# A change to a kernel

A Trainium2 kernel in raw Bass. Each change is traced through the code before it is run; then its result is given, and at the end why.

## The inputs

From the reference program:

~~~python
D_MODEL = 1024
BATCH = 1
SEQ = 256
DEPTH = 2
GRID_W = 64
CTX_LEN = 256
HEAD_DIM = 64
MIX_WIDTH = D_MODEL
A_HEADS = 6
A_KV = 2
A_WINDOW = 128
A_BLOCK = 128
B_HEADS = 4
B_KV = 2
B_BLOCK = 128
C_HEADS = 6
NA_KH = 8
NA_KW = 16
D_FF = 2816
ROPE_THETA = 10000.0
EPS = 1e-6
N_MOD = 9
NEG = -1e30
KV_WIDTHS = (A_KV, A_KV, B_KV, B_KV, C_HEADS, C_HEADS)
W_IN_COLS = MIX_WIDTH + sum(KV_WIDTHS) * HEAD_DIM
DEPTH_2 = 1
RWKV_HEADS = 8
RWKV_HEAD_DIM = 64
RWKV_DIM = RWKV_HEADS * RWKV_HEAD_DIM
RWKV_W_LORA = 64
RWKV_A_LORA = 64
RWKV_G_LORA = 128
RWKV_GN_EPS = 64e-5
MLA_HEADS = 8
MLA_Q_LORA = 256
MLA_KV_LORA = 128
MLA_NOPE_DIM = 64
MLA_ROPE_DIM = 32
MLA_V_DIM = 64
MLA_DIM = MLA_HEADS * MLA_V_DIM
ROPE_BASE = 10000.0
DIFF_HEADS = 4
DIFF_QK_DIM = 64
DIFF_V_DIM = 2 * DIFF_QK_DIM
DIFF_DIM = DIFF_HEADS * DIFF_V_DIM
REL_BUCKETS = 32
REL_MAX_DISTANCE = 128
CONV_WIDTH = 3
N_BRANCHES = 3
Q_BLOCK = 128
NORM_EPS = 1e-6
MLA_COLS = MLA_Q_LORA + MLA_KV_LORA + MLA_ROPE_DIM
def setup_inputs(seed=0):
    out = dict(first_inputs(seed))
    for name, value in second_inputs(seed + 1).items():
        if name != "x":
            out[name + "_2"] = value
    return out
def setup_inputs(seed=0):
    import zlib
    import numpy as np
    out = dict(_drawn_inputs(seed))
    spreads = {}
    factors = {'norm_ffn1': 8.0,
     'norm_mix': 8.0,
     'q_norm_glob': 8.0,
     'k_norm_glob': 8.0,
     'sink_win': 8.0,
     'rpb_nbr': 8.0,
     'norm_ffn2': 8.0,
     'b_gate_2': 2.699,
     'rwkv_w2_2': 38.654,
     'rwkv_a0_2': 5.447,
     'rwkv_k_k_2': 22.506,
     'rwkv_k_a_2': 3.374,
     'rwkv_ln_w_2': 16.006,
     'rwkv_ln_b_2': 36.051,
     'mla_q_norm_2': 8.0,
     'mla_kv_norm_2': 7.249,
     'diff_subln_2': 12.447,
     'ffn_conv_b_2': 13.861,
     'norm_ffn_2': 5.307}
    for name, (base, spread) in spreads.items():
        noise = np.random.default_rng([zlib.crc32(name.encode()), seed]).standard_normal(out[name].shape)
        drawn = base * np.exp(spread * noise) if base else spread * noise
        out[name] = jnp.asarray(drawn.astype(out[name].dtype))
    for name, factor in factors.items():
        out[name] = (out[name] * factor).astype(out[name].dtype)
    return out
~~~

## The kernel

This version passes the check below. Parts that the changes do not touch are left out, as marked.

~~~python
import numpy as np
import concourse.bass as bass
from concourse import mybir
from concourse.alu_op_type import AluOpType as ALU
F32 = mybir.dt.float32
F32R = mybir.dt.float32r
I32 = mybir.dt.int32
ACT = mybir.ActivationFunctionType
AX = mybir.AxisListType
P = 128
D = 1024
KC = D // P
S = 256
T = 2 * S
FF = 2816
FC = FF // P
L1 = 2
HD = 64
NMOD = 9
EPS = 1e-6
NEG = -1e30
SLAB = KC * 2 * P
NBR_ROWS = 4
NBR_COLS = 64
NBR_DR = 2 * NBR_ROWS - 1
# ... lines 26 to 54 left out
def q_columns():
    base = {"win": 0, "glob": 6 * HD, "nbr": 10 * HD}
    cols = []
# ... lines 58 to 72 left out
class Columns:
    def __init__(self):
        self.at, self.n = {}, 0
# ... lines 76 to 78 left out
def vector_columns():
    v = Columns()
    for l in range(L1):
        v.add(("b_ada", l), NMOD * KC)
    for l in range(L1):
# ... lines 84 to 86 left out
        v.add(("k_gain", l), 1)
        v.add(("sink", l), 6)
    v.add("norm_final", KC)
# ... lines 90 to 95 stand in the diff
        v.add(n, 4)
    v.add("mla_q_norm", 2)
    v.add("mla_kv_norm", 1)
    v.add("subln", 1)
    v.add("norm_ffn_2", KC)
    for j in range(3):
        v.add(("conv_w", j), 2 * FC)
    v.add("conv_b", 2 * FC)
# ... lines 104 to 107 left out
VC = vector_columns()
# ... lines 109 to 122 left out
    c.kept = c.n
# ... lines 124 to 134 left out
def constants():
    t = np.zeros((P, CC.n), np.float32)
    def put(name, a):
        a = np.asarray(a, np.float32)
        t[:, CC.at[name]:CC.at[name] + a.shape[1]] = a
    p = np.arange(P)
    put("ident", np.eye(P))
    put("ones", np.ones((P, P)))
    put("half_ones", (p[:, None] // 64 == p[None, :] // 64))
    put("swap", (p[:, None] == (p[None, :] ^ 32)))
    put("fold", np.stack([(p == 32 * q + s) for q in range(4) for s in range(2)], 1))
    tok = np.arange(S)
    inv = (np.float32(10000.0) ** (-np.arange(16, dtype=np.float32) / np.float32(16))).astype(np.float32)
    ang = np.concatenate([(tok // 64).astype(np.float32)[:, None] * inv,
                          (tok % 64).astype(np.float32)[:, None] * inv], 1)
    put("cos", np.cos(ang).T[p % 32])
    put("sin", np.sin(ang).T[p % 32] * np.where(p % 64 < 32, -1.0, 1.0)[:, None])
    q = np.arange(2 * P).reshape(2, P)
    m = np.where(np.abs(q[:, :, None] - tok[None, None, :]) <= 128, 0.0, NEG)
    put("win_mask", m.transpose(1, 0, 2).reshape(P, 2 * S))
    c = p % 64
    start = np.clip(c - 8, 0, NBR_COLS - 16)[:, None]
    kc = np.arange(NBR_COLS)[None, :]
    put("nbr_mask", np.where((kc >= start) & (kc < start + 16), 0.0, NEG))
    put("causal", np.where(p[:, None] >= p[None, :], 0.0, NEG))
    s, tt = (p % CH)[:, None], np.arange(CH)[None, :]
    lev = [(tt // (2 << n) == s // (2 << n)) & (tt // (1 << n) > s // (1 << n)) for n in range(6)]
    put("level", np.concatenate(lev, 1))
    put("strict", s < tt)
    put("incl", s <= tt)
    put("ident64", s == tt)
    put("eps", np.full((P, 1), EPS))
    put("eps_squared", np.full((P, 1), EPS * EPS))
    put("eps64", np.full((P, 1), HD * EPS))
    put("gn_eps", np.full((P, 1), 64e-5))
    put("sub_eps", np.full((P, 1), 1e-5))
    inv2 = (np.float32(10000.0) ** (-np.arange(0, MR, 2, dtype=np.float32) / np.float32(MR))).astype(np.float32)
    put("inv_freq", inv2[p % 16][:, None])
    put("rope_sign", np.where(p % 32 < 16, -1.0, 1.0)[:, None])
    return t
def bucket_starts():
    n = np.arange(0, 256)
    nf = np.maximum(n, 1).astype(np.float32)
    large = 16 + (np.log(nf / np.float32(16)) / np.float32(np.log(8.0)) * 16).astype(np.int32)
# ... lines 179 to 196 stand in the diff
    at = L1 * ADA_PANELS * P * ADA_TILES * P
    g, j = 0, ADA_FIRST
    for p in out:
# ... lines 200 to 206 stand in the diff
PHASE = {p.name: p for p in PHASES}
def panel_array(name, inp):
    def tiles(w, cols=None):
        w = np.asarray(w)
        if cols is not None:
            w = w[:, cols]
        k, n = w.shape
        return w.reshape(k // P, P, n // P, P).transpose(2, 1, 0, 3)
    def pairs(t):
        n, p, k, c = t.shape
        return t.reshape(n // 2, 2, p, k, c).transpose(0, 2, 1, 3, 4).reshape(n // 2, p, 2 * k, c)
    def wide(w, cols, width):
        w = np.asarray(w)[:, cols]
        n = w.shape[1] // width
        t = w.reshape(KC, P, n, width).transpose(2, 1, 0, 3)
# ... lines 222 to 229 stand in the diff
    if kind in ("down1", "down2"):
        t = tiles(inp[f"w_ffn{kind[4]}_down"][l])
        return t.reshape(KC, P, 2, 11, P).transpose(0, 2, 1, 3, 4).reshape(16, P, 11, P)
    if kind == "in":
        of = dict(zip("qkv", (q_columns(),) + kv_columns()))
        return pairs(tiles(inp["w_in"][l], sum([of[x][P * c:P * c + P] for x, c in IN_TILES], [])))
    if kind == "out":
        t = tiles(np.asarray(inp["w_out"][l])[q_columns(), :])[:, :, ATT, :]
# ... lines 238 to 264 left out
def lay_out(inp):
    stream = np.empty(STREAM_SIZE, np.float32)
    for l in range(L1):
        a = panel_array(("ada", l), inp)
        stream[l * a.size:(l + 1) * a.size].reshape(a.shape)[...] = a
    for p in PHASES:
        a = panel_array(p.name, inp)
# ... lines 272 to 277 stand in the diff
    def put_rows(name, v):
        v = np.asarray(v).reshape(1, -1)
        vec[:, VC.at[name]:VC.at[name] + v.shape[1]] = v
    for l in range(L1):
        put(("b_ada", l), inp["b_ada"][l])
        for n in ("norm_ffn1", "norm_mix", "norm_ffn2"):
            put((n, l), inp[n][l])
        put(("q_gain", l), inp["q_norm_glob"][l], 2)
# ... lines 286 to 300 left out
    def fm(x):
        x = np.asarray(x)
        return x.T.reshape(-1, P, x.shape[0]).transpose(1, 0, 2)
    uq = np.asarray(inp["mla_w_uq_2"][0]).reshape(2, P, MH, MN + MR).transpose(1, 0, 2, 3)
    half = MR // 2
    uq = np.concatenate([uq, uq[..., MN + half:], uq[..., MN:MN + half]], 3)
    ukv = np.asarray(inp["mla_w_ukv_2"][0]).reshape(P, MH, 2, MN).transpose(0, 2, 1, 3)
    small = np.concatenate([
        uq.reshape(P, -1), ukv.reshape(P, -1),
        np.concatenate([np.asarray(inp["rwkv_w2_2"][0]), np.asarray(inp["rwkv_a2_2"][0])], 0),
# ... lines 311 to 317 stand in the diff
        "pos_row": np.ascontiguousarray(np.broadcast_to(pos, (P, S))),
        "pos_col": np.ascontiguousarray(pos.reshape(2, P).T),
    }
# ... lines 321 to 324 left out
class Engine:
    def __init__(self, nc, queue, name):
        self.q, self.sem, self.n, self.seen = queue, nc.alloc_semaphore(name), 0, {}
    def after(self, *marks):
        for m in marks:
            if m is None:
                continue
            if isinstance(m, list):
                self.after(*m)
                continue
            sem, value = m
            if self.seen.get(sem.name, 0) < value:
                self.q.wait_ge(sem, value)
                self.seen[sem.name] = value
    def do(self, instruction):
        self.n += 1
        instruction.then_inc(self.sem, 1)
        return (self.sem, self.n)
    def last(self):
        return (self.sem, self.n) if self.n else None
class Count:
    def __init__(self, base, step=0, reg=None):
        self.base, self.step, self.reg = base, step, reg
    def plus(self, n):
        v = self.base + n
        return v if self.reg is None else self.reg * self.step + v
    def of(self, table):
        v = table[self.base]
        return v if self.reg is None else self.reg * (table[self.base + self.step] - v) + v
    def static(self):
        return self.reg is None
    def times(self, n):
        return Count(self.base * n, self.step * n, self.reg)
class Stream:
    def __init__(self, nc, e, source, buffers):
        self.nc, self.e, self.source = nc, e, source
        self.raw, self.hi, self.lo = buffers
        self.s_raw = [nc.alloc_semaphore(f"panel_loaded_{i}") for i in range(2)]
        self.s_hi = nc.alloc_semaphore("weights_hi_done")
        self.s_lo = nc.alloc_semaphore("weights_lo_done")
        self.s_ada = nc.alloc_semaphore("ada_panel_multiplied")
        self.s_pe = nc.alloc_semaphore("panel_multiplied")
# ... lines 367 to 373 stand in the diff
            self.there.setdefault(kind, []).append(count[slot])
            self.before.setdefault(kind, []).append(held[slot])
            held[slot] = (self.s_ada if kind == "ada" else self.s_lo, n + 1)
        self.s_first = [nc.alloc_semaphore(f"first_ada_panel_loaded_{j}") for j in range(ADA_FIRST)]
        for kind in (self.slot, self.there, self.before):
# ... lines 379 to 387 stand in the diff
        before = self.before[kind][n.base]
        if before is not None:
            values = [b[1] if b else None for b in self.before[kind]]
            sp.wait_ge(before[0], n.of(values))
        at = k.times(size).plus(offset)
        sp.dma_start(self.raw[slot][:, 0:tiles * P], self.source[bass.ds(at, size)].rearrange("(p n) -> p n", p=P))\
            .then_inc(self.s_raw[slot], 16)
    def load_first(self, j, dst):
        size = P * ADA_TILES * P
# ... lines 397 to 421 stand in the diff
        a, v = self.e.A.q, self.e.V.q
        s = Count(ph.first + j.base, j.step, j.reg)
        raw, to, n = self.raw[self.slot["own"][s.base]], s.base % 2, ph.tiles * P
        a.wait_ge(self.s_raw[self.slot["own"][s.base]], s.of(self.there["own"]))
        if not s.static() or s.base >= 2:
            a.wait_ge(self.s_pe, s.plus(-1))
        a.activation(self.hi[to][:, 0:n], raw[:, 0:n], ACT.Copy).then_inc(self.s_hi, 1)
# ... lines 429 to 431 left out
    def split_piece(self, ph, k, piece):
        a, v = self.e.A, self.e.V
        g = ph.first + k
        slot, to, half = self.slot["own"][g], g % 2, ph.tiles * P // 2
        cols = slice(half * (piece // 2), half * (piece // 2) + half)
        if piece == 0:
            a.q.wait_ge(self.s_raw[slot], self.there["own"][g])
            if g >= 2:
                a.q.wait_ge(self.s_pe, g - 1)
            self.first_half = a.do(a.q.activation(self.hi[to][:, cols], self.raw[slot][:, cols], ACT.Copy))
        elif piece == 2:
            a.q.activation(self.hi[to][:, cols], self.raw[slot][:, cols], ACT.Copy).then_inc(self.s_hi, 1)
# ... lines 444 to 455 left out
    def split_hi(self, ph, k, i):
        a, g, cols = self.e.A, ph.first + k, self.quarter(ph, i)
        slot, to = self.slot["own"][g], g % 2
        if i == 0:
            a.q.wait_ge(self.s_raw[slot], self.there["own"][g])
            a.q.wait_ge(self.s_pe, g - 1)
# ... lines 462 to 467 left out
    def split_lo(self, ph, k, i):
        v, g, cols = self.e.V, ph.first + k, self.quarter(ph, i)
        slot, to = self.slot["own"][g], g % 2
# ... lines 471 to 478 left out
    def run(self, name, multiply, evacuate, finish=None, ppg=1, loop=True, second=None, third=None, early=False, ahead=False):
        ph = PHASE[name]
        k = PHASES.index(ph)
        after = PHASES[k + 1] if k + 1 < len(PHASES) else None
# ... lines 483 to 486 left out
        def group(m):
# ... lines 488 to 494 left out
            lag = not m.static() or m.base >= 1
# ... lines 496 to 501 left out
            for part in range(ppg):
                nxt = Count(m.base * ppg + part + 1, m.step * ppg, m.reg)
                if nxt.static() and nxt.base == 1 and early:
                    pass
                elif not nxt.static() or nxt.base < ph.n:
                    self.split(ph, nxt)
# ... lines 508 to 526 stand in the diff
                                                  mybir.EngineType.DVE]) as i:
                for u in range(body):
                    group(Count(2 + u, body, i))
            for m in range(2 + body * rounds, n_groups):
# ... lines 531 to 535 left out
        done = Count(ph.first + ph.n)
        if second:
            second(Count(m - 1), (g0 + m - 1) % 2)
            third(Count(m - 1), (g0 + m - 1) % 2)
        if ahead:
# ... lines 541 to 548 stand in the diff
        if finish:
            finish(Count(m), (g0 + m) % 2, Count(g0 + m))
        self.groups += n_groups
def build(nc, ins, out):
    class e:
        pass
    e.T = Engine(nc, nc.tensor, "pe_done")
    e.A = Engine(nc, nc.scalar, "act_done")
    e.V = Engine(nc, nc.vector, "dve_done")
    e.G = Engine(nc, nc.gpsimd, "pool_done")
# ... lines 559 to 565 stand in the diff
    wlo = [sb(f"wlo{i}", [P, SLAB], F32R) for i in range(2)]
    H_AT = (nc.sbuf_base + 31) // 32 * 32
    h = sb("h", [P, KC, T])
    u_hi = sb("u_hi", [P, KC, T], F32R)
    u_lo = sb("u_lo", [P, KC, T], F32R)
    gates = nc.alloc_sbuf_tensor_at("gates", [P, 3 * KC, T], F32, offset=H_AT)[:, :, S:T]
    sil = [sb(f"sil{i}", [P, T]) for i in range(2)]
    prod = [sb(f"prod{i}", [P, T]) for i in range(2)]
    ssq = sb("ssq", [P, T])
    mod = sb("mod", [P, 2, L1 * NMOD * KC])
    mod_a = sb("mod_a", [P, L1, 3, 2, KC])
    mod_g = sb("mod_g", [P, L1, 3, 2, KC])
    arena_size = FC * T * 4 * 2
    ARENA_AT = (nc.sbuf_base + 31) // 32 * 32
    sb("arena", [P, arena_size // 4])
    bank_pairs = [nc.alloc_psum_tensor(f"bank{i}", [P, 1024], F32) for i in range(4)]
    banks = [bank_pairs[i // 2][:, 512 * (i % 2):512 * (i % 2) + 512] for i in range(8)]
    tables = [None, CC.kept]
    def cst(name, width=P, k=0):
        o = CC.at[name] + k
        if o >= CC.kept:
            return tables[0][:, o - tables[1]:o - tables[1] + width]
# ... lines 588 to 593 stand in the diff
            self.at = 0
        def new(self, name, shape, dt=F32):
            size = int(np.prod(shape[1:])) * 4
            t = nc.alloc_sbuf_tensor_at(name, shape, dt, offset=ARENA_AT + self.at)
            self.at += (size + 31) // 32 * 32
            assert self.at <= arena_size, (name, self.at, arena_size)
            return t
    s_vec, s_const, s_tok = [nc.alloc_semaphore(n) for n in ("vectors_loaded", "constants_loaded", "tokens_loaded")]
    st = Stream(nc, e, ins["stream"], (raw, whi, wlo))
    ar = Arena()
    first_ada = [ar.new(f"first_ada{j}", [P, SLAB]) for j in range(ADA_FIRST)]
    sp = nc.sync
    sp.dma_start(vec[:, :], ins["vec"]).then_inc(s_vec, 16)
    for j in range(2):
        st.load_first(j, first_ada[j][:, :])
    sp.dma_start(h[:, :, :], ins["tokens"]).then_inc(s_tok, 16)
    sp.dma_start(const[:, :], ins["const"][:, 0:CC.kept]).then_inc(s_const, 16)
    for j in range(2, 6):
        st.load_first(j, first_ada[j][:, :])
    st.load("own", Count(0), Count(0), PHASES[0].offset, PHASES[0].tiles)
# ... lines 614 to 619 stand in the diff
    pool = e.G
# ... lines 621 to 627 stand in the diff
            o = (l * 6 + hh) * NBR_DR
            pool.q.dma_start(stage[o:o + NBR_DR, pad:pad + RPB_W],
                             ins["rpb"][l, hh, 7 - (NBR_ROWS - 1):7 + NBR_ROWS, :]).then_inc(s_rpb, 16)
            n_rpb += 16
    pool.q.wait_ge(s_rpb, n_rpb)
    copies = skew[0:NBR_COLS * rows * SKEW].rearrange("(c r n) -> r c n", c=NBR_COLS, r=rows)
    source = stage[:, :].rearrange("r (o n) -> r o n", o=1)
    for i in range(8):
        pool.after((st.s_ada, ADA_FIRST + 2 + i))
        pool.q.dma_start(copies[:, 8 * i:8 * i + 8, :], source.to_broadcast([rows, 8, SKEW])).then_inc(s_rpb, 16)
# ... lines 638 to 645 left out
    s_row = nc.alloc_semaphore("mod_rows_copied")
    s_fold = nc.alloc_semaphore("mod_rows_folded")
    s_mod = nc.alloc_semaphore("mod_biased")
# ... lines 649 to 651 left out
    ada_done = [0]
    def ada_fold(x):
        pe.q.wait_ge(s_row, x.plus(1))
        if not x.static() or x.base >= 1:
            pe.q.wait_ge(s_mod, x.plus(0))
        for c in range(2):
            r = pe.q.matmul(banks[7][:, 8 * c:8 * c + 8], row[:, c * P:(c + 1) * P], cst("fold", 8), start=True, stop=True)
        r.then_inc(s_fold, 1)
        dve.q.wait_ge(s_fold, x.plus(1))
        at_ = x.times(KC).plus(0)
        bias = vec[:, bass.ds(at_ + VC.at[("b_ada", 0)], KC)].rearrange("p (o q c) -> p o q c", o=1, c=2)
# ... lines 663 to 675 stand in the diff
            for q in range(4):
                r = pe.q.matmul(banks[6][32 * q:32 * q + 32, 0:256], csil[:, 2 * k + i, :],
                                weights[:, i * D + q * 256:i * D + q * 256 + 256],
                                start=(k == 0 and i == 0), stop=(k == ADA_PART - 1 and i == 1))
        r.then_inc(st.s_ada, 1)
        if k == ADA_PART - 1:
            dve.q.wait_ge(st.s_ada, j.plus(1))
            if not x.static() or x.base >= 1:
                dve.q.wait_ge(s_fold, x.plus(0))
            dve.q.tensor_copy(row, banks[6][:, 0:256]).then_inc(s_row, 1)
    def ada_last(j):
        if (j + 1) % ADA_PART == 0:
            ada_fold(Count((j + 1) // ADA_PART - 1))
        ada_done[0] = (j + 1) // ADA_PART
    def ada_panels_first(start, end):
        pe.after((s_vec, 16), c_ready)
        for j in range(start, end):
            pe.q.wait_ge(st.s_first[j], 16)
            if j == ADA_PART:
# ... lines 695 to 714 stand in the diff
        dve.after(mods_ready[0])
    s_sq = nc.alloc_semaphore("square_done")
    s_ss = nc.alloc_semaphore("square_added")
# ... lines 718 to 720 left out
    def add_square(c, n, count=None, weighted=None):
# ... lines 722 to 737 left out
    def last_squares(n, marks, count=None, weighted=None, then=None):
# ... lines 739 to 744 left out
        for part, mark in enumerate(marks):
# ... lines 746 to 758 left out
    def norm_scale(n, twice=False, then=None):
# ... lines 760 to 775 left out
        for x in parts:
            pe.after(*(squared if x == 1 and twice else [squared[x]]))
            act.after(pe.do(sums(x, tmp, False, True)))
            r = act.do(act.q.activation(inv[:, x, :], banks[4 + x][:, 0:2], ACT.Sqrt, scale=1.0 / D,
                                        bias=cst("eps_squared" if x == 1 and twice else "eps", 1)))
# ... lines 781 to 801 left out
    def norm(streams, coeff, then, twice=False, rd=None):
        rd = rd or norm_scale(streams * S, twice, then)
        scale_bank = [banks[5 if twice else 4], banks[5]]
        ph = PHASE[then] if then else None
# ... lines 806 to 831 left out
        def narrow_hi(g, par, marks):
            done = []
            for i, (c, s) in enumerate(g):
                act.after(marks[i], free[par])
                B = coeff(c, s)[1]
                done.append(act.do(act.q.activation(u_hi[columns(c, s)], sil[par][:, i * S:i * S + S], ACT.Identity,
                                                    bias=B if B is not None else 0.0)))
            return done
        def narrow_lo(g, par, done):
            for i, (c, s) in enumerate(g):
                dve.after(done[i])
                B = coeff(c, s)[1]
# ... lines 844 to 847 left out
        def wide_hi(g, par, marks):
            act.after(marks[0], free[par])
            for i, (c, s) in enumerate(g):
                A, B = coeff(c, s)
# ... lines 852 to 860 left out
        before = None
        for x, g in enumerate(groups):
# ... lines 863 to 868 left out
            before = (narrow_lo if slim else wide_lo, g, par, done)
# ... lines 870 to 885 left out
    def pair_products(par, slot, x, n, ready=None):
# ... lines 887 to 898 left out
    def tile_of(slot, t, width=P):
# ... lines 900 to 903 left out
    s_sil = nc.alloc_semaphore("gate_activated")
    s_hh = nc.alloc_semaphore("hidden_hi_done")
    s_hl = nc.alloc_semaphore("hidden_lo_done")
# ... lines 907 to 922 left out
    def gate_up(name, n, ready, x, hidden):
        h0 = hidden_count[0]
        first = [ready]
        def multiply(par, part, slot):
            return pair_products(par, slot, x, n, first.pop() if first else None)
        def evacuate(m, par, G, done):
            k = Count(h0 + m.base, m.step, m.reg)
            act.q.wait_ge(st.s_pe, at(done))
            if not G.static() or G.base >= 2:
                act.q.wait_ge(st.s_ev, G.plus(-1))
            act.q.activation(sil[par][:, 0:n], banks[2 * par][:, 0:n], ACT.Silu).then_inc(s_sil, 1)
# ... lines 934 to 938 left out
        st.run(name, multiply, evacuate, finish_hidden(n, hidden, h0), early=name != ("up1", 0), ahead=True)
        hidden_count[0] += FC
    def down(name, n, gates, hidden, then, weight=None):
# ... lines 942 to 952 left out
        def evacuate(m, par, G, done):
            dve.q.wait_ge(st.s_pe, at(done))
# ... lines 955 to 963 left out
        st.run(name, multiply, evacuate, ppg=2, early=True)
# ... lines 965 to 994 left out
    step = top.new("bucket_step", [P, 3 * P])
# ... lines 996 to 998 left out
    top.at = arena_size - MAP_BYTES
    prow = top.new("pos_row", [P, S], I32)
    def bias_map():
        s_pos = nc.alloc_semaphore("positions_loaded")
# ... lines 1003 to 1009 stand in the diff
        z = pool.do(pool.q.tensor_tensor(steps[:, :, 1:NBUCKET], table[:, :, 1:NBUCKET], table[:, :, 0:NBUCKET - 1],
                                     ALU.subtract))
        for qt in range(2):
# ... lines 1013 to 1032 left out
    ada_last(ADA_FIRST - 1)
    mod_scales(0, 0)
    for l in range(L1):
        last = l == L1 - 1
        ready = norm(2, mod_coeff(l, 0), ("up1", l)) if l else norm(2, mod_coeff(l, 0), None, rd=first_scale)
        gate_up(("up1", l), T, ready, u, hidden)
        if l == 0:
# ... lines 1040 to 1049 stand in the diff
        ar = Arena()
        q_at = ARENA_AT + ar.at
        qT = ar.new(f"qT{l}", [P, QCHUNKS, qn])
        k_at = ARENA_AT + ar.at
        kT = ar.new(f"kT{l}", [P, KCHUNKS, T])
        vt = ar.new(f"v{l}", [P, 4, 5 * P])
        tab = ar.new(f"tables{l}", [P, CC.at["causal"] - CC.kept])
# ... lines 1057 to 1067 left out
        s_tab = nc.alloc_semaphore(f"tables_loaded{l}")
        pool.q.dma_start(tab[:, :], ins["const"][:, CC.kept:CC.at["causal"]]).then_inc(s_tab, 16)
        tab_ready = (s_tab, 16)
        s_nbr = nc.alloc_semaphore(f"nbr_bias_loaded{l}")
# ... lines 1072 to 1076 left out
        for half in range(2):
            for hh in range(6):
                o = (l * 6 + hh) * NBR_DR * SKEW + NBR_COLS - 1
                src = skew[o:o + NBR_COLS * pitch].rearrange("(c n) -> c n", n=pitch)[:, 0:NBR_DR * SKEW]
                src = src.rearrange("c (r j) -> c r j", j=SKEW)[:, :, 0:NBR_COLS]
                dst = nbr[64 * half:64 * half + 64, hh, half:half + NBR_DR, :]
                pool.q.dma_start(dst, src).then_inc(s_nbr, 16)
# ... lines 1084 to 1089 stand in the diff
        rms = sb(f"rms{l}", [P, 24])
        half_cols = cst("half_ones").rearrange("p (a b) -> p a b", b=64)[:, :, 0]
        squares = {("q", 3): prod[0], ("q", 4): prod[1], ("k", 1): sil[0]}
        spread = sil[1]
        v_feat, rope_tmp = diag, prod[0][:, 0:S]
        at_tile = {x: i for i, x in enumerate(IN_TILES)}
        in_first, out_first = PHASE[("in", l)].first, PHASE[("out", l)].first
# ... lines 1097 to 1112 left out
        def in_tile(i):
# ... lines 1114 to 1118 left out
            step = 2 if n == T else 4
            for kc in range(KC):
                r = three(bank[:, 0:n], tile_of(g % 2, (i % 2) * KC + kc), chunk_of(u, kc, 0, n), kc == 0, kc == KC - 1)
                if kc == KC - 1 and i % 2 == 1:
                    r.then_inc(st.s_pe, 1)
# ... lines 1124 to 1134 left out
            waiting.append(tile_out(kind, c, n, j, bank, (st.s_pe, g + 1) if i % 2 else half_done))
        def first_tiles():
# ... lines 1137 to 1139 left out
            for kc in range(KC):
                pe.after(ready[kc])
                first = three(places[0][1][:, 0:n[0]], tile_of(in_first % 2, kc), chunk_of(u, kc, 0, n[0]), kc == 0, kc == KC - 1)
# ... lines 1143 to 1146 left out
            second.then_inc(st.s_pe, 1)
# ... lines 1148 to 1181 left out
        def head_sums():
# ... lines 1183 to 1191 left out
            def evacuate():
                act.after(done)
                nq = 2 * (qn // P)
                for x in range(2):
                    q_root = act.do(act.q.activation(rms[:, 8 * x:8 * x + nq], bank[:, 8 * x:8 * x + nq], ACT.Sqrt,
                                                     bias=cst("eps64", 1), scale=1.0))
# ... lines 1198 to 1244 left out
        def out_tile(i):
# ... lines 1246 to 1250 left out
            step = 2 if qn == T else 4
            for k in range(4):
# ... lines 1253 to 1255 left out
                if k == 3 and i % 4 == 3:
                    r.then_inc(st.s_pe, 1)
# ... lines 1258 to 1279 left out
        def flush():
            while waiting:
# ... lines 1282 to 1327 left out
        def scores(i):
            c, stream, qt = units[i]
# ... lines 1330 to 1338 left out
        def exponentials(i):
            c, stream, qt = units[i]
# ... lines 1341 to 1345 left out
            bias = None
            if stream == 0 and kind == "win":
                bias, left = cst("win_mask", S, qt * S).rearrange("p (o n) -> p o n", o=1).to_broadcast([P, 2, S]), b[:, :, 0:S]
                dve.after(tab_ready)
            if stream == 0 and kind == "nbr":
                dve.after(prepared["nbr"])
                first = NBR_DR - NBR_ROWS - 2 * qt
                h0_ = 2 * (c - 5)
                bias = nbr[:, h0_:h0_ + 2, first:first + NBR_ROWS, :].rearrange("p h r c -> p h (r c)")
# ... lines 1355 to 1376 left out
        def normalise(i):
            c, stream, qt = units[i]
# ... lines 1379 to 1388 left out
        def transposes(i, s):
            c, stream, qt = units[i]
# ... lines 1391 to 1407 left out
        def values(i):
            if i % 2 == 0:
                return
            c, stream, _ = units[i]
# ... lines 1412 to 1421 left out
        def split_y(i):
            if i % 2 == 0:
                return
            c, stream, _ = units[i]
            col = slice(stream * S, stream * S + S)
# ... lines 1427 to 1434 left out
        for i in range(len(units) + 4):
            here = min(i, len(units) - 1)
# ... lines 1437 to 1451 left out
                split_y(i - 4)
            fill(1.5 * share)
            if i == len(units):
# ... lines 1455 to 1481 stand in the diff
    act.after((st.s_ev, st.groups))
    pe.after((st.s_ev, st.groups))
    ar = Arena()
# ... lines 1485 to 1488 left out
    s_tab2, s_wag, s_row_pos = [nc.alloc_semaphore(n) for n in ("tables_2_loaded", "w_a_g_loaded", "pos_row_loaded")]
    tab2_ready, wag_ready, pr_ready = (s_tab2, 16), (s_wag, 16), (s_row_pos, 16)
    def second_block_tables():
        sp.wait_ge(*hidden_free)
        sp.dma_start(prow[:, :], ins["pos_row"]).then_inc(s_row_pos, 16)
        sp.dma_start(wag[:, :], ins["small"][:, SM_WA:SM_N]).then_inc(s_wag, 16)
        sp.dma_start(tab[:, :], ins["const"][:, CC.at["causal"]:CC.n]).then_inc(s_tab2, 16)
    first = []
# ... lines 1497 to 1522 left out
    def place(name, shape, at_, dt=F32):
        return nc.alloc_sbuf_tensor_at(name, shape, dt, offset=ARENA_AT + at_)
# ... lines 1525 to 1538 left out
    s_side = nc.alloc_semaphore("side_panel_evacuated")
# ... lines 1540 to 1551 left out
    def side_quarter(n, q):
        name, k = side_list[n]
        g = PHASE[name].first + k
        slot, b = g % 2, q // 2
# ... lines 1556 to 1570 left out
        if q == 3:
            r.then_inc(st.s_pe, 1)
    def side_evac(n):
        name, k = side_list[n]
        act.q.wait_ge(st.s_pe, PHASE[name].first + k + 1)
# ... lines 1576 to 1641 left out
    R, K_, V_ = mix[:, 0:4, :], mix[:, 4:8, :], mix[:, 8:12, :]
# ... lines 1643 to 1791 left out
    def part(t, c, k, hp):
# ... lines 1793 to 1873 left out
    for n in range(1, 6):
# ... lines 1875 to 1889 left out
        for t_, first_bank in ((Tm, 2), (TT, 4))[final:]:
            for j in range(2):
                cols = slice(512 * j, 512 * j + 512)
# ... lines 1893 to 1903 left out
    s_small = nc.alloc_semaphore("uq_ukv_loaded")
    pool.after(tmt, mt_copied, level_added)
    pool.q.dma_start(smalls[:, :], ins["small"][:, 0:SM_WA]).then_inc(s_small, 16)
# ... lines 1907 to 2008 left out
    def group_norm():
# ... lines 2010 to 2014 left out
        for i in range(2):
            cols = slice(512 * i, 512 * i + 512)
# ... lines 2017 to 2058 left out
    def causal_attention(name, units, score, prepare, n_maps, pv, stat, free, probs, probs_t, twin, before):
# ... lines 2060 to 2071 left out
        def exponentials(i):
# ... lines 2073 to 2079 left out
            for m in range(n_maps):
# ... lines 2081 to 2084 left out
                ex = act.do(act.q.activation(probs[i % N_PROBS][:, m, 0:nk], bank[:, 0:nk], ACT.Exp, bias=st_[:, m:m + 1],
                                             accum_out=st_[:, 2 + m:3 + m]))
# ... lines 2087 to 2204 left out
    def diff_norm():
# ... lines 2206 to 2216 left out
        rows = diff_squares[:, :, :].rearrange("p c (t f) -> p (c t) f", f=P)
# ... lines 2218 to 2278 left out
    s_br = nc.alloc_semaphore("branch_merged")
# ... lines 2280 to 2288 left out
    s_gate = nc.alloc_semaphore("gate_activated_2")
    def branch_evac(m, par, G, done):
        c = m.base
        act.q.activation(by_branch[:, :, c, :], by_branch[:, :, c, :], ACT.Sigmoid).then_inc(s_gate, 1)
        dve.q.wait_ge(st.s_pe, at(done))
# ... lines 2294 to 2309 left out
    def wo_evac(m, par, G, done):
        dve.q.wait_ge(st.s_pe, at(done))
# ... lines 2312 to 2323 left out
    over = [pe.last(), act.last(), (st.s_pe, st.panels_done("w_o"))]
# ... lines 2325 to 2331 left out
    s_cu, s_cv, s_tap, s_cs, s_cp = [nc.alloc_semaphore(n) for n in (
        "conv_in_copied", "conv_last_tap", "conv_tap", "conv_gate_activated", "conv_product")]
    h0 = hidden_count[0]
# ... lines 2335 to 2341 stand in the diff
            act.q.wait_ge(s_tap, m.times(4).plus(-4))
            act.q.wait_ge(s_cp, m.plus(-1))
        for b in range(2):
            act.q.activation(cu[par][:, b, 2:S + 2], banks[2 * par + b][:, 0:S], ACT.Copy)
        for b in range(2):
            r = act.q.activation(cv[par][:, b, :], banks[2 * par + b][:, 0:S], ACT.Identity,
                                 scale=vdyn(("conv_w", 2), m, b), bias=vdyn("conv_b", m, b))
        r.then_inc(st.s_ev, 1)
        dve.q.wait_ge(st.s_ev, G.plus(1))
        for tap in (1, 0):
            for b in range(2):
                if tap == 0:
                    dve.q.wait_ge(s_tap, m.times(4).plus(1 + b))
# ... lines 2355 to 2357 left out
    def up_product(m, par):
        act.q.wait_ge(s_tap, m.times(4).plus(3))
        act.q.activation(sil[par][:, 0:S], cv[par][:, 0, :], ACT.Silu).then_inc(s_cs, 1)
        dve.q.wait_ge(s_cs, m.plus(1))
        dve.q.wait_ge(s_tap, m.times(4).plus(4))
        if not m.static() or m.base >= 2:
            dve.q.wait_ge(s_hh, Count(h0 + m.base, m.step, m.reg).plus(-1))
# ... lines 2365 to 2383 left out
    def down2_evac(m, par, G, done):
        dve.q.wait_ge(st.s_pe, at(done))
# ... lines 2386 to 2391 left out
        add_square(at(m), S, count=k)
# ... lines 2393 to 2397 left out
    s_out = nc.alloc_semaphore("result_stored")
# ... lines 2399 to 2403 left out
def kernel(**inputs):
# ... lines 2405 to 2408 left out
    ins = {k[3:]: nc.dram_tensor(k, a.shape, mybir.dt.from_np(a.dtype), kind="ExternalInput").ap()
# ... lines 2410 to 2415 left out
~~~

## The check

Each version is built for the chip and then run in the instruction-level simulator with its race detector on. The run must end, and the outputs must be finite and agree with the reference within bounds. A version can fail by a data race, a semaphore race, a deadlock, NaN or inf, wrong values, a read of memory that it has not written, or a refusal by the build. The simulator fills memory that was never written with NaN and refuses most reads of bytes that still belong to an earlier tile. The race detector takes semaphore waits and drains, with what follows from them, as order. Queue order serves between TensorE's matmuls and transposes, except in the row-tile case below; on another engine it does not order a compute instruction's write after an earlier compute instruction's read, whatever the distance. It also counts as data races, when nothing orders them, two engines on one PSUM bank and 32-partition quadrant, reads included; two matmuls from different row tiles of one tiling mode into one bank and quadrant; and two Pool instructions in which different Q7 cores both read or both write the same 16 partitions, the cores being counted from each operand's start partition. A wait on an engine's compute instruction covers its earlier compute instructions. Most reads of SBUF or PSUM bytes last written under another tensor's name are refused, padding included.

## Change 1, to the kernel above

~~~diff
--- before.py
+++ after.py
@@ -90,6 +90,7 @@
     v.add("c", KC)
     v.add("c_ctx", KC)
     v.add("norm_mix_2", KC)
+    v.kept = v.n
     v.add("b_gate_2", 3 * KC)
     v.add("mu", 14)
     for n in ("w0", "a0", "k_k", "k_a", "r_k", "ln_w", "ln_b"):
@@ -179,18 +180,23 @@
     b = np.where(n < 16, n, np.minimum(large, NBUCKET - 1))
     return [int(n[b >= k][0]) for k in range(1, NBUCKET)]
 class Phase:
-    def __init__(self, name, n, tiles, mod=0):
-        self.name, self.n, self.tiles, self.mod = name, n, tiles, mod
+    def __init__(self, name, n, tiles, ada=()):
+        self.name, self.n, self.tiles, self.ada = name, n, tiles, tuple(ada)
+    def ada_below(self, k):
+        return sum(a < k for a in self.ada)
 ADA_TILES = 16
 ADA_PANELS = 36
 ADA_FIRST = 8
 ADA_PART = 4
+UP_BODY = 4
 def phases():
     out = []
     for l in range(L1):
-        m = 1 - l
-        out += [Phase(("up1", l), FC, 16, FC * m), Phase(("down1", l), 16, 11, 14 * m), Phase(("in", l), 9, 16),
-                Phase(("out", l), 4, 16), Phase(("up2", l), FC, 16, FC * m), Phase(("down2", l), 16, 11, 6 * m)]
+        up = [k for k in range(1, FC) if k % UP_BODY or k >= FC - 4]
+        down = range(0, 14, 2)
+        out += [Phase(("up1", l), FC, 16, up), Phase(("down1", l), 16, 11, () if l else down), Phase(("in", l), 9, 16),
+                Phase(("out", l), 4, 16), Phase(("up2", l), FC, 16, () if l else up),
+                Phase(("down2", l), 16, 11, () if l else down[:-1])]
     out += [Phase("rwkv_in", 7, 16), Phase("diff_in", 6, 16), Phase("mla_in", 2, 16),
             Phase("gate_in", 12, 16), Phase("branch", 8, 12), Phase("w_o", 4, 16),
             Phase("up_2", FC, 16), Phase("down_2", 16, 11)]
@@ -200,7 +206,7 @@
         p.offset, p.first, p.first_ada = at, g, j
         at += p.n * P * p.tiles * P
         g += p.n
-        j += p.mod
+        j += len(p.ada)
     assert j == L1 * ADA_PANELS
     return out, at
 PHASES, STREAM_SIZE = phases()
@@ -222,8 +228,10 @@
         return t.reshape(n, P, KC * width // P, P)
     kind, l = name if isinstance(name, tuple) else (name, 0)
     if kind == "ada":
-        w = np.asarray(inp["w_ada"][l]).reshape(ADA_PART, 2, P, NMOD, D)
-        return w.transpose(3, 0, 2, 1, 4).reshape(ADA_PANELS, P, ADA_TILES, P)
+        w = np.asarray(inp["w_ada"][l])
+        rows = w.reshape(ADA_PART, 2, P, NMOD, D).transpose(3, 0, 2, 1, 4).reshape(ADA_PANELS, P, ADA_TILES, P)
+        cols = w.reshape(D, ADA_PANELS, 2, P).transpose(1, 3, 2, 0).reshape(ADA_PANELS, P, ADA_TILES, P)
+        return np.concatenate([rows[:ADA_FIRST], cols[ADA_FIRST:]], 0) if l == 0 else cols
     if kind in ("up1", "up2"):
         f = "ffn" + kind[2]
         return np.concatenate([tiles(inp[f"w_{f}_gate"][l]), tiles(inp[f"w_{f}_up"][l])], 2)
@@ -272,6 +280,7 @@
         assert a.shape == (p.n, P, p.tiles, P), (p.name, a.shape)
         stream[p.offset:p.offset + a.size].reshape(a.shape)[...] = a
     vec = np.zeros((P, VC.n), np.float32)
+    c_rows = np.stack([np.asarray(inp[n]).reshape(-1) for n in ("c", "c_ctx")])
     def put(name, v, repeat=1):
         v = np.tile(np.asarray(v).reshape(-1), repeat).reshape(-1, P).T
         vec[:, VC.at[name]:VC.at[name] + v.shape[1]] = v
@@ -311,7 +320,9 @@
         np.asarray(inp["rwkv_g2_2"][0])], 1)
     pos = np.asarray(inp["positions_2"]).reshape(-1).astype(np.int32, copy=False)
     return {
-        "stream": stream, "vec": vec, "const": constants(),
+        "stream": stream, "vec": np.ascontiguousarray(vec[:, :VC.kept]), "const": constants(),
+        "vec_2": np.ascontiguousarray(vec[:, VC.kept:]),
+        "c_rows": np.ascontiguousarray(np.broadcast_to(c_rows, (P, 2, D))),
         "tokens": np.concatenate([fm(inp["x"][0]), fm(inp["ctx"][0])], 2),
         "rpb": np.ascontiguousarray(inp["rpb_nbr"]),
         "small": np.ascontiguousarray(small),
@@ -367,7 +378,7 @@
         self.s_ev = nc.alloc_semaphore("group_evacuated")
         self.groups = 0
         self.slot, self.there, self.before = {}, {}, {}
-        held, count = [None, None], [0, 0]
+        held, count = [None, (self.s_ada, ADA_FIRST)], [0, 0]
         def place(kind, n, slot):
             count[slot] += 16
             self.slot.setdefault(kind, []).append(slot)
@@ -379,9 +390,9 @@
             kind["ada"] = [None] * ADA_FIRST
         for ph in PHASES:
             for k in range(ph.n):
-                place("own", ph.first + k, 0 if k < ph.mod else k % 2)
-                if k < ph.mod:
-                    place("ada", ph.first_ada + k, 1)
+                place("own", ph.first + k, 0 if ph.ada else k % 2)
+                if k in ph.ada:
+                    place("ada", ph.first_ada + ph.ada_below(k), 1)
     def load(self, kind, n, k, offset, tiles):
         sp, size = self.nc.sync, P * tiles * P
         slot = self.slot[kind][n.base]
@@ -397,25 +408,33 @@
         self.nc.sync.dma_start(dst, self.source[j * size:(j + 1) * size].rearrange("(p n) -> p n", p=P))\
             .then_inc(self.s_first[j], 16)
     def load_rest(self, second_block):
+        def ada_panel(ph, k, step):
+            if k.base in ph.ada:
+                j = Count(ph.first_ada + ph.ada_below(k.base), step, k.reg)
+                self.load("ada", j, j, 0, ADA_TILES)
+        before = None
         for ph in PHASES:
+            body = UP_BODY if ph.ada and ph.n == FC else 2
+            step = ph.ada_below(2 + body) - ph.ada_below(2)
             def panel(k):
                 if ph is not PHASES[0] or not k.static() or k.base > 0:
                     self.load("own", Count(ph.first + k.base, k.step, k.reg), k, ph.offset, ph.tiles)
-                if k.base < ph.mod:
-                    j = Count(ph.first_ada + k.base, k.step, k.reg)
-                    self.load("ada", j, j, 0, ADA_TILES)
-            lead = 2 if ph.mod in (0, ph.n) else ph.mod + 2
-            loops = (ph.n - lead) // 2 if ph.n >= 6 else 0
-            for k in range(lead if loops else ph.n):
+                if k.base > 0:
+                    ada_panel(ph, Count(k.base - 1, k.step, k.reg), step)
+                elif before is not None:
+                    ada_panel(before, Count(before.n - 1), 0)
+            loops = (ph.n - body) // body if ph.n >= 6 else 0
+            for k in range(2 if loops else ph.n):
                 panel(Count(k))
             if ph.name == "rwkv_in":
                 second_block()
             if loops:
                 with self.nc.sync.Fori(0, loops) as i:
-                    for k in range(2):
-                        panel(Count(lead + k, 2, i))
-                for k in range(lead + 2 * loops, ph.n):
+                    for k in range(body):
+                        panel(Count(2 + k, body, i))
+                for k in range(2 + body * loops, ph.n):
                     panel(Count(k))
+            before = ph
     def panels_done(self, name):
         return PHASE[name].first + PHASE[name].n
     def split(self, ph, j):
@@ -508,19 +527,21 @@
                 elif after is not None:
                     self.split(after, Count(0))
                 panel = Count(ph.first + m.base * ppg + part, m.step * ppg, m.reg)
-                if m.base * ppg + part < ph.mod:
-                    j = Count(ph.first_ada + m.base * ppg + part, m.step * ppg, m.reg)
-                    self.ada(j, lag or part > 0)
                 pe.wait_ge(self.s_lo, panel.plus(1))
                 if part == 0 and (not G.static() or G.base >= 2):
                     pe.wait_ge(self.s_ev, G.plus(-1))
                 multiply(par, part, panel.base % 2).then_inc(self.s_pe, 1)
             if lag and finish:
                 finish(prev, 1 - par, prevG)
-        body = ADA_PART if ph.mod == ph.n and ppg == 1 else 2
+            if m.base == 1 and name in self.rows:
+                self.rows[name]()
+            for k in range(m.base * ppg, m.base * ppg + ppg):
+                if k in ph.ada:
+                    self.ada(Count(ph.first_ada + ph.ada_below(k), step, m.reg))
+        body = UP_BODY if ph.ada and ppg == 1 else 2
         rounds = (n_groups - 4) // body
-        alike = ph.mod <= 2 * ppg or ph.mod >= (2 + body * rounds) * ppg
-        if loop and rounds >= 2 and alike:
+        step = ph.ada_below((2 + body) * ppg) - ph.ada_below(2 * ppg)
+        if loop and rounds >= 2:
             for m in range(2):
                 group(Count(m))
             with self.nc.Fori(0, rounds, engines=[mybir.EngineType.PE, mybir.EngineType.Activation,
@@ -541,8 +562,6 @@
             for piece in (0, 1, 2, 3):
                 self.split_piece(after, 1, piece)
         evacuate(Count(m), (g0 + m) % 2, Count(g0 + m), done)
-        if ph.mod:
-            self.ada_last(ph.first_ada + ph.mod - 1)
         if second:
             second(Count(m), (g0 + m) % 2)
             third(Count(m), (g0 + m) % 2)
@@ -559,7 +578,10 @@
     pe, act, dve = e.T, e.A, e.V
     def sb(name, shape, dt=F32):
         return nc.alloc_sbuf_tensor(name, shape, dt)
-    vec = sb("vec", [P, VC.n])
+    vec = sb("vec", [P, VC.kept])
+    c_row_at = (nc.sbuf_base + 31) // 32 * 32
+    c_row = sb("c_row", [P, D])
+    vec_2 = nc.alloc_sbuf_tensor_at("vec_2", [P, VC.n - VC.kept], F32, offset=c_row_at)
     const = sb("const", [P, CC.kept])
     raw = [sb(f"raw{i}", [P, SLAB]) for i in range(2)]
     whi = [sb(f"whi{i}", [P, SLAB], F32R) for i in range(2)]
@@ -588,6 +610,8 @@
         return const[:, o:o + width]
     def vcol(name, k=0, width=1):
         o = VC.at[name] + k
+        if o >= VC.kept:
+            return vec_2[:, o - VC.kept:o - VC.kept + width]
         return vec[:, o:o + width]
     class Arena:
         def __init__(self):
@@ -614,6 +638,7 @@
     for j in range(6, ADA_FIRST):
         st.load_first(j, first_ada[j][:, :])
     loaded = [(s_vec, 16), (s_const, 16), (s_tok, 16)]
+    s_vec2 = nc.alloc_semaphore("vectors_2_loaded")
     s_rpb = nc.alloc_semaphore("rpb_moved")
     rows = L1 * 6 * NBR_DR
     skew = nc.dram_tensor("skew", [(NBR_COLS + 1) * rows * SKEW], F32, kind="Internal").ap()
@@ -621,7 +646,11 @@
     stage = sb("rpb_rows", [rows, SKEW])
     pad = (SKEW - 2) // 2 + 1 - RPB_W // 2 - 1
     zeroed = pool.do(pool.q.memset(stage[:, :], 0.0))
+    s_rows = nc.alloc_semaphore("c_rows_loaded")
+    c_ctx_row = nc.alloc_sbuf_tensor_at("c_ctx_row", [P, D], F32, offset=ARENA_AT + arena_size - 4 * D)
     pool.after(zeroed, (st.s_ada, ADA_FIRST))
+    pool.q.dma_start(c_row[:, :], ins["c_rows"][:, 0, :]).then_inc(s_rows, 16)
+    pool.q.dma_start(c_ctx_row[:, :], ins["c_rows"][:, 1, :]).then_inc(s_rows, 16)
     n_rpb = 0
     for l in range(L1):
         for hh in range(6):
@@ -663,13 +692,9 @@
         dve.q.tensor_tensor(mod[:, :, bass.ds(at_, KC)].rearrange("p s (q c) -> p s q c", c=2),
                             banks[7][:, 0:16].rearrange("p (c q s) -> p s q c", c=2, q=4),
                             bias.to_broadcast([P, 2, 4, 2]), ALU.add).then_inc(s_mod, 1)
-    def ada_panel(j, weights=None):
+    def ada_panel(j, weights):
         k = j.base % ADA_PART
         x = Count(j.base // ADA_PART, j.step // ADA_PART, j.reg)
-        if weights is None:
-            slot = st.slot["ada"][j.base]
-            weights = raw[slot]
-            pe.q.wait_ge(st.s_raw[slot], j.of(st.there["ada"]))
         if k == 0 and x.base > ada_done[0]:
             ada_fold(Count(x.base - 1, x.step, x.reg))
         for i in range(2):
@@ -695,20 +720,53 @@
                 pe.after((s_const, 16))
                 dve.after((s_vec, 16))
             ada_panel(Count(j), first_ada[j])
-    st.ada, st.ada_last = (lambda j, fold: ada_panel(j)), ada_last
+    c_ctx_psum, unread = bank_pairs[3][:, :], bank_pairs[2][:, :]
+    s_unread = nc.alloc_semaphore("unread_product_written")
+    def ada_dots(j):
+        slot = st.slot["ada"][j.base]
+        dve.q.wait_ge(st.s_raw[slot], j.of(st.there["ada"]))
+        for c in range(2):
+            if j.base > ADA_FIRST or c:
+                dve.q.wait_ge(s_unread, j.times(2).plus(c - 2 * ADA_FIRST))
+            w = raw[slot][:, c * D:(c + 1) * D]
+            for s, (rows, product) in enumerate(((c_row[:, :], unread), (c_ctx_psum, w))):
+                col = j.times(2).plus(c)
+                to = mod[:, s, col:col + 1] if j.static() else mod[:, s, bass.ds(col, 1)]
+                r = dve.q.scalar_tensor_tensor(out=product, in0=w, scalar=1.0, in1=rows, op0=ALU.mult, op1=ALU.mult,
+                                               accum_out=to)
+                if s == 0:
+                    r.then_inc(s_unread, 1)
+        r.then_inc(st.s_ada, 1)
+    def rows_first():
+        act.after((s_rows, 32), (s_mod, 2))
+        act.do(act.q.activation(c_row[:, :], c_row[:, :], ACT.Silu))
+        dve.after(act.do(act.q.activation(c_ctx_psum, c_ctx_row[:, :], ACT.Silu)))
+    def rows_again():
+        act.after((s_rows, 48))
+        dve.after(act.do(act.q.activation(c_ctx_psum, c_ctx_row[:, :], ACT.Silu)))
+    st.ada, st.rows = ada_dots, {("up1", 0): rows_first, ("up2", 0): rows_again}
     mods_ready = [None]
+    def mod_biased(l, x, n):
+        o = l * NMOD + x
+        if o < ADA_FIRST // ADA_PART:
+            dve.after((s_mod, ADA_FIRST // ADA_PART))
+            return
+        dve.after((st.s_ada, ADA_PART * (o + n)))
+        here = mod[:, :, o * KC:(o + n) * KC]
+        bias = vcol(("b_ada", l), x * KC, n * KC).rearrange("p (o k) -> p o k", o=1)
+        dve.after(dve.do(dve.q.tensor_tensor(here, here, bias.to_broadcast([P, 2, n * KC]), ALU.add)))
     def mod_part(l, x, s):
         o = (l * NMOD + x) * KC
         return mod[:, s, o:o + KC]
     def mod_scales(l, n):
-        dve.after((s_mod, ada_done[0]))
+        mod_biased(l, 3 * n, 2)
         for s in range(2):
             name = ("norm_ffn1", "norm_mix", "norm_ffn2")[n]
             mods_ready[0] = dve.do(dve.q.scalar_tensor_tensor(
                 out=mod_a[:, l, n, s, :], in0=mod_part(l, 3 * n + 1, s), scalar=1.0, in1=vcol((name, l), 0, KC),
                 op0=ALU.add, op1=ALU.mult))
     def mod_gates(l, n):
-        dve.after((s_mod, ada_done[0]))
+        mod_biased(l, 3 * n + 2, 1)
         for s in range(2):
             mods_ready[0] = dve.do(dve.q.tensor_scalar(mod_g[:, l, n, s, :], mod_part(l, 3 * n + 2, s),
                                                        1.0 if n == 1 else 0.5, None, ALU.mult))
@@ -1003,7 +1061,7 @@
         pool.after(loaded, pool.last())
         pool.q.dma_start(prow[:, :], ins["pos_row"]).then_inc(s_pos, 16)
         pool.q.dma_start(pcol[:, :], ins["pos_col"]).then_inc(s_pos, 16)
-        pool.after((s_pos, 32), (st.s_pe, PHASE[("out", L1 - 1)].first + 2))
+        pool.after((s_pos, 32), (s_vec2, 16), (st.s_pe, PHASE[("out", L1 - 1)].first + 2))
         table = vcol("rel_bias", 0, NBUCKET * DH).rearrange("p (h b) -> p h b", h=DH)
         pool.after(pool.do(pool.q.tensor_copy(bucket[:, 0:S], prow[:, :])))
         pool.after(pool.do(pool.q.tensor_copy(pcolf[:, :], pcol[:, :])))
@@ -1040,10 +1098,13 @@
             mod_gates(0, 0)
             mod_scales(0, 1)
             mod_gates(0, 1)
+        else:
+            mod_gates(1, 1)
+            mod_scales(1, 2)
+            mod_gates(1, 2)
         down(("down1", l), T, mod_gate(l, 0), hidden, ("in", l))
         if l == 0:
             mod_scales(0, 2)
-            mod_gates(0, 2)
         ready = norm(2, mod_coeff(l, 1), ("in", l))
         qn = S if last else T
         streams_q = qn // S
@@ -1084,6 +1145,8 @@
                 n_nbr += 16
         nbr_loaded = (s_nbr, n_nbr)
         if last:
+            pool.after((st.s_ada, L1 * ADA_PANELS))
+            pool.q.dma_start(vec_2[:, :], ins["vec_2"]).then_inc(s_vec2, 16)
             map_ready = bias_map()
         neg_sink = sb(f"neg_sink{l}", [P, 6])
         stat = sb(f"stat{l}", [P, 3, 4, 2])
@@ -1455,27 +1518,30 @@
                 root_table()
         for _ in work:
             pass
+        if l == 0:
+            pool.after((st.s_pe, PHASE[("out", l)].first + PHASE[("out", l)].n))
+            pool.q.dma_start(c_ctx_row[:, :], ins["c_rows"][:, 1, :]).then_inc(s_rows, 16)
         streams = 1 if last else 2
         ready = norm(streams, mod_coeff(l, 2), ("up2", l))
         hid = hidden_s if last else hidden
         gate_up(("up2", l), streams * S, ready, u, hid)
         if l == 0:
-            for n in range(2):
-                mod_scales(1, n)
+            mod_gates(0, 2)
+            mod_scales(1, 0)
             mod_gates(1, 0)
-            mod_gates(1, 1)
         if last:
             both_gains = sb("both_gains", [P, KC])
             dve.do(dve.q.tensor_tensor(both_gains[:, :], vcol("norm_final", 0, KC), vcol("norm_mix_2", 0, KC), ALU.mult))
         down(("down2", l), streams * S, mod_gate(l, 2), hid, "rwkv_in" if last else ("up1", 1), "norm_final" if last else None)
         if l == 0:
-            mod_scales(1, 2)
-            mod_gates(1, 2)
+            mod_scales(1, 1)
     def scaled_rows(gain, rd, chunks=range(KC)):
         dve.after(*rd)
         return [dve.do(dve.q.scalar_tensor_tensor(out=h[:, c, 0:S], in0=h[:, c, 0:S], scalar=vcol(gain, c),
                                                   in1=banks[4][:, 0:S], op0=ALU.mult, op1=ALU.mult))
                 for c in chunks]
+    for engine in (pe, act, dve):
+        engine.after((s_vec2, 16))
     hidden_free = (st.s_pe, PHASE[("down2", L1 - 1)].first + 16)
     ready = norm(1, lambda c, s: (both_gains[:, c:c + 1], None), "rwkv_in", twice=True)
     dve.after((st.s_ev, st.groups))
@@ -2335,7 +2401,8 @@
     first.append(ready)
     def vdyn(name, m, b):
         o = VC.at[name] + b * FC + m.base
-        return vec[:, o:o + 1] if m.static() else vec[:, bass.ds(m.reg * m.step + o, 1)]
+        o -= VC.kept
+        return vec_2[:, o:o + 1] if m.static() else vec_2[:, bass.ds(m.reg * m.step + o, 1)]
     def up_evac(m, par, G, done):
         act.q.wait_ge(st.s_pe, at(done))
         if not m.static() or m.base >= 2:
~~~

### Trace

1. The hunks, in diff order.
- `v.kept` splits the vector table; `vec` shrinks and `vec_2` shares bytes with `c_row`.
- `Phase.ada` lists the panels that carry an ada panel; `UP_BODY = 4`; `phases()` assigns the lists.
- `panel_array("ada")` stores panels from 8 on with output features on partitions. `lay_out` adds `vec_2` and `c_rows`.
- `Stream.__init__` seeds slot 1 with `(s_ada, 8)` and recomputes `slot`, `there`, `before`.
- `load_rest` issues each ada load one panel late, with new loops. `run` moves `self.ada` after the matmuls and evacuation lag.
- `build` adds `c_row`, `c_ctx_row` (last 4096 bytes of the arena), `s_vec2`, `s_rows`.
- `ada_dots` runs on VectorE with banks 4 to 7, `raw[1]`, `mod`, `s_unread`, `s_ada`. `rows_first`/`rows_again` fill banks 6 and 7.
- `mod_biased` adds the bias. `mod_scales`/`mod_gates` calls move. Waits on `s_vec2` are added, and `vdyn` reads `vec_2`.

2. Panel counts. For up phases, k in 1..21 with `k % 4` nonzero gives 16, and k=20 enters by `k >= 18`: 17. `range(0, 14, 2)` is 0,2,...,12: 7; `down[:-1]` is 6. The first layer holds 17+7+17+6 = 47, the second layer's up1 17. 8+64 = 72 = `L1 * ADA_PANELS`, so the assert holds.

3. Layout of the new panels: `w.reshape(D, 36, 2, P).transpose(1, 3, 2, 0)` puts feature `256j + 128c + p` on partition p, with D inputs per half c. `ada_dots` uses `raw[slot][:, c*D:(c+1)*D]` and column `2j + c`. Panel 8 starts at column 16, which is part 2. That agrees with `mod_part`.

4. Consumer loops. In up1, `run` has 22 groups, body 4, rounds 4, covering 2..17. `step = ada_below(6) - ada_below(2)` counts 2, 3, 5: 3. The first trip takes k=2,3,5; the last takes 14,15,17; 16 is skipped rightly, since base 4 is not in the list. In down1, `ppg=2`, 8 groups, body 2, rounds 2: groups 2..5, so k=4,6 then 8,10, step 2. Groups 6 and 7 are static, k=12 only. The consumers take exactly 7 panels, and 6 in down2.

5. Loader, up phase: `loops = (22-4)//4 = 4`, panels 2..17, ada k one lower, 1..16. Bases 1,2,3 are in the list, base 4 is not; step 3. The rest, 17..20, is static, and 21 is issued at the next phase's panel 0 through `before`. This agrees with step 4.

6. Loader, down1: body is 2, because `ph.n == FC` is false. `step = ada_below(4) - ada_below(2)` = 2-1 = 1. `loops = (16-2)//2 = 7`, covering panels 2..15. Inside, base 3 calls `ada_panel` with k.base 2, which is in `ph.ada`; the membership test sees the base only. On trip i the load is index `1 + i` for k = 2 + 2i.
- i=0: k=2, index 1.
- i=3: k=8, index 4.
- i=5: k=12, index 6, the last legitimate one.
- i=6: k=14, which is not in the list, yet index 7 is loaded. Its j is 25+7 = 32, the first panel of up2.

Does anything stop that seventh trip? No condition on the register is printed in `load_rest`, and `load` ends in an unconditional `sp.dma_start`. One extra DMA is issued into `raw[1]`.

7. What the extra load waits for. Down1's ada indices are 25..31. `before` for index 1 (j=26) is `(s_ada, 26)`, for the next 27, so trip i waits 26+i. Trip 6 waits s_ada >= 32. Down1 supplies 32: 8+17+7. The extra transfer therefore starts.

8. Who else writes `raw[1]` then? The next phase is "in", without ada. Its panel 1 sits in slot 1 and its recorded predecessor is `held[1] = (s_ada, 32)`. The loader knows nothing of the extra transfer, so `sp.wait_ge` for that panel also asks only s_ada >= 32. Two DMAs into the same `raw[1]` bytes have no wait between them. The Trainium skill's DMA page says two DMAs through the same engine or queue are not ordered, and only the completion semaphore orders them. This is an unordered write after write.

9. The same trip adds 16 to `s_raw[1]` that `there` does not count. The split of "in" panel 1 can then pass on the extra transfer's increment while the right panel is still landing, so a read race follows too. Down2 repeats the mistake with indices 6 and 7.

10. `ada_dots` on VectorE. For each c, the s=0 instruction reads `w` and increments `s_unread`; s=1 has `out=product` equal to `w`. The wait on `s_unread` asks `2j + c - 16`: for j=8, c=1 it is 1, which guards the reuse of `unread`. Does a wait stand between s=0's read and s=1's write of the same `w`? None is printed there. Under the check's rule, VectorE queue order does not order a write after an earlier read. This is a second race, first met in up1 at j=8. Operands are otherwise legal: one PSUM input at most, fp32 outputs, both SBUF inputs from partition 0.

11. `rows_first`: waits for `s_rows` 32 (both transfers) and `s_mod` 2, so banks 6 and 7 are finished with the folds. VectorE waits on the ScalarE write. `c_ctx_row` holds the last 4096 bytes of 90112; `first_ada` ends at 65536, so there is no overlap there. `rows_again` asks 48 after one more DMA.

12. `mod_biased` counts. After up1, s_ada is 25; `mod_gates(0,1)` asks 24. After down1 it is 32; `mod_scales(0,2)` asks 4*8 = 32. After up2 it is 49; `mod_gates(1,0)` asks 48. After down2 it is 55, and `mod_scales(1,1)` has o=12, n=2 and asks 56. Panel 56 is multiplied by VectorE itself in the following up1, behind this wait. That is a deadlock, but a later one.

13. `vec_2` over `c_row`: loaded after `(st.s_ada, 72)`, so every dot is done; PE, ACT and DVE wait `s_vec2` before the second block, and `bias_map` waits it on Pool. The access is ordered.

14. Weighing. Three faults stand. The VectorE overwrite of `w` (up1) and the two unordered DMAs into `raw[1]` (end of down1) are met before the 55-against-56 wait after down2. Both earlier faults are races over memory. The forecast is a data race as the first failure, with the deadlock waiting behind it.

Verdict before the run: it fails with a data race (chance of passing: 3 in 100).

### Result

The version failed with a data race.

~~~text
RaceCondition: Single-core race (core 0)
WRITE(raw1) without proper synchronization with prior op WRITE(raw1) that updates panel_loaded_1 to 400, but this WRITE only waited on panel_loaded_1 >= 384. Both are SDMA packets (numbered per (queue, engine) ring, over the whole run, in the order their producers registered them): prior is packets on HWDGE queue of SP (qSPDynamicHW) engines 0,1,2,3,4,5,6,7,8,9,10,11,12,13,14,15 (#73 on engine 0); current is packets on HWDGE queue of SP (qSPDynamicHW) engines 0,1,2,3,4,5,6,7,8,9,10,11,12,13,14,15 (#75 on engine 0): same ring (engine 0), but no packet from #73 up to (not including) #75 carries  [cut]
Prior Instruction I-17727 :  SP DMACopy out=[dt.float32@raw1_set:[[2048, 128], [1, 2048]], R64[SP_bcreg0_lo:SP_bcreg0_hi]] in=[dt.float32@in_stream_set:R[SP_tmp_17725][[2048, 128], [1, 2048]], R64[SP_bcreg0_lo:SP_bcreg0_hi]] queue=qSPDynamicHW mode=Copy oob_is_err=True cce_op=AluOpType.bypass single_packet=False ant_dge_precooked=True  update:S[panel_loaded_1]+=16
Current Instruction I-17733 :  SP DMACopy wait:S[ada_panel_multiplied]>=32 out=[dt.float32@raw1_set:[[2048, 128], [1, 2048]]] in=[dt.float32@in_stream_set+27787264:[[2048, 128], [1, 2048]]] queue=qSPDynamicHW mode=Copy oob_is_err=True cce_op=AluOpType.bypass single_packet=False ant_dge_precooked=True  update:S[panel_loaded_1]+=16
~~~

## Trying a fix

Steps 6 to 8 found it: I-17727 is down1's seventh-trip load, raising `panel_loaded_1` from 384 to 400; I-17733, at offset 27787264, is panel 1 of "in", waiting only for 32. The message is cut. The patch also cures step 9's down2 trips and step 12's wait.

~~~diff
--- before.py
+++ after.py
@@ -425,4 +425,6 @@
                     ada_panel(before, Count(before.n - 1), 0)
             loops = (ph.n - body) // body if ph.n >= 6 else 0
+            if ph.ada:
+                loops = min(loops, ph.ada[-1] // body)
             for k in range(2 if loops else ph.n):
                 panel(Count(k))
@@ -1100,4 +1102,5 @@
             mod_gates(0, 1)
         else:
+            mod_scales(1, 1)
             mod_gates(1, 1)
             mod_scales(1, 2)
@@ -1534,6 +1537,4 @@
             dve.do(dve.q.tensor_tensor(both_gains[:, :], vcol("norm_final", 0, KC), vcol("norm_mix_2", 0, KC), ALU.mult))
         down(("down2", l), streams * S, mod_gate(l, 2), hid, "rwkv_in" if last else ("up1", 1), "norm_final" if last else None)
-        if l == 0:
-            mod_scales(1, 1)
     def scaled_rows(gain, rd, chunks=range(KC)):
         dve.after(*rd)
~~~

The bound gives 12 // 2 = 6 trips in down1, 10 // 2 = 5 in down2 and still 4 in the up phases; the remaining panels are static, so membership is exact. `mod_scales(1, 1)` now waits for 56 when `s_ada` is 72. Step 10's overwrite went unreported through 24 dot panels. Left-out uses of the PSUM banks and of the arena's last 4096 bytes remain the main risk. Chance of passing: 66 in 100.

The patched version ran through, but was refused by a rule of the check.

~~~text
negative_wait: it waits on a semaphore against a negative constant, or a register that may be negative, for which a chip waits for ever: leave such a wait out: ['SP_tmp_17797']
loaded_wait: it waits on a semaphore against a value that is loaded from memory and that nothing bounds; a chip waits for ever on a negative one: load it with value_load(min_val=, max_val=), which asserts them, or wait against max(value, 0): ['SP_tmp_17797']
~~~

### A second try, on top of the first

The first fault is gone: the run completed, and the check then refused one wait. The text names only `SP_tmp_17797`, so placing it rests on the arithmetic. In the first layer's up2, the looped ada load starts at j = 32 with step 3. `before` gives `(s_lo, 51)` there, as out's panel 3 last held slot 1 (22 + 16 + 9 + 4), but `(s_ada, 35)` at 35. `load` keeps the first semaphore and interpolates: 51 - 16i on `s_lo`, a falling value of the wrong kind. Change 1's late loading put this first panel inside the loop. Every ada table entry must name `s_ada`. The `s_lo` wait is redundant: the own panel k + 1, issued just before, already waits for own panel k's split, hence all earlier ones.

~~~diff
--- before.py
+++ after.py
@@ -384,5 +384,5 @@
             self.slot.setdefault(kind, []).append(slot)
             self.there.setdefault(kind, []).append(count[slot])
-            self.before.setdefault(kind, []).append(held[slot])
+            self.before.setdefault(kind, []).append((self.s_ada, n) if kind == "ada" else held[slot])
             held[slot] = (self.s_ada if kind == "ada" else self.s_lo, n + 1)
         self.s_first = [nc.alloc_semaphore(f"first_ada_panel_loaded_{j}") for j in range(ADA_FIRST)]
~~~

The loop in up2 now waits for `s_ada` at 32 + 3i, positive and rising. At j = 32 the own load of panel 2 has already waited for `s_lo` 53, above the 51 that frees `raw[1]`. All other ada entries keep their values, including 8 from the seed, and own entries are untouched. What remains is another refused wait on a left-out line or a value mismatch that the report did not show. Chance of passing: 88 in 100.

The patched version passed the check.

The run confirms that the two patches together pass; no run tested the moved `mod_scales(1, 1)` alone, and the patched version was not run on a chip. The last patch cures the mixed wait. The first gives up the early placement of `mod_scales(1, 1)`. "Every ada table entry must name `s_ada`" is too strong: a static first load would also do. `load` still takes `before[0]` unchecked; comparing both entries' semaphores there would catch a recurrence.

## Why change 1 failed

The deciding rule comes from the Trainium skill's DMA page: one queue does not order a later DMA's write after an earlier DMA's write; a wait for the earlier one's full completion count does. Before the change, `lead` was `ph.mod + 2` in the down phases, so their ada loads were static and never met a register-driven trip. A chip is harmed too: the extra transfer can supply the count that the next panel's reader expects.

The second fault has another rule. A looped wait has one semaphore, taken from the base entry, so both entries that `of` interpolates must count on that semaphore. Before the change, the first ada panel of `up2`, the one that follows a panel of `out` in slot 1, was loaded statically. The interpolated values on the four trips are 51, 35, 19 and 3, so none is negative. The check refused a register that nothing bounds, and that run reported no race: each own load issued earlier had already waited for a later split, which VectorE runs after the dots of the ada panel before. The last patch therefore puts the right count into the wait and satisfies the check; it adds no order that these loads lacked.

The trace in hindsight. Steps 6 to 8 decided the first failure.

Step 10 is false where it says "This is a second race, first met in up1 at j=8." The first run passed `up1` without reporting it, and the same `ada_dots` lines stand in the patched version. No printed wait separates that read and write; why the detector accepts them is not shown, and the pass does not settle the chip. Step 14's "Both earlier faults" counts this one as well, so only one fault of the two remains there.

Step 5 compared panel numbers and steps, and these hold. It did not ask which semaphore the `before` table names at each end of a step; that is where the second failure lay.

Step 12's deadlock recounts correctly: 8 + 17 + 7 + 17 + 6 = 55 against 56. It was never met in a run, because the first try moved the call behind the second layer's `up1`, where the count is 72.

To carry over. When a loader's membership test moves into a register-driven loop, check the list at every trip's actual index, the last above all, and compare the loader's loop range with the consumer's. Check as well that the table entries which a looped wait interpolates all name one semaphore, the first trip's above all.
